# A change to a kernel

A Trainium2 kernel in Tile for eight cores. Each change is traced through the code before it is run; then its result is given, and at the end why.

## The inputs

From the reference program:

~~~python
D_MODEL = 1024
BATCH = 1
SEQ = 256
DEPTH = 2
N_MIXERS = 3
D_FF = 2816
RMS_EPS = 1e-6
S5_WIDTH = D_MODEL
S5_GROUP = 16
S5_GROUPS = S5_WIDTH // S5_GROUP
S5_STATE = 64
S5_CHUNK = 128
S5_DT_MIN = 1e-3
S5_DT_MAX = 1e-1
SB_HEAD_DIM = 64
SB_HEADS = D_MODEL // SB_HEAD_DIM
SB_BLOCK = 128
LRU_WIDTH = D_MODEL
LRU_BLOCK_WIDTH = 256
LRU_BLOCKS = LRU_WIDTH // LRU_BLOCK_WIDTH
LRU_CONV = 4
LRU_C = 8.0
N_S5 = len(range(0, DEPTH, N_MIXERS))
N_SB = len(range(1, DEPTH, N_MIXERS))
N_LRU = len(range(2, DEPTH, N_MIXERS))
kernel_name = "hybrid_s5_stickbreak_rglru_macaron"
~~~

The reference program's inputs, by name, type and shape, before any split over the cores:

~~~text
x: bfloat16 [1, 256, 1024]
ffn1_norm: bfloat16 [2, 1024]
ffn1_w_in: bfloat16 [2, 1024, 5632]
ffn1_w_out: bfloat16 [2, 2816, 1024]
mix_norm: bfloat16 [2, 1024]
ffn2_norm: bfloat16 [2, 1024]
ffn2_w_in: bfloat16 [2, 1024, 5632]
ffn2_w_out: bfloat16 [2, 2816, 1024]
final_norm: bfloat16 [1024]
s5_w_in: bfloat16 [1, 1024, 1024]
s5_lam_re: bfloat16 [1, 64, 64]
s5_lam_im: bfloat16 [1, 64, 64]
s5_log_dt: bfloat16 [1, 64]
s5_b_re: bfloat16 [1, 64, 64, 16]
s5_b_im: bfloat16 [1, 64, 64, 16]
s5_c_re: bfloat16 [1, 64, 16, 64]
s5_c_im: bfloat16 [1, 64, 16, 64]
s5_d: bfloat16 [1, 1024]
s5_w_out: bfloat16 [1, 1024, 2048]
sb_w_qkv: bfloat16 [1, 1024, 3072]
sb_w_out: bfloat16 [1, 1024, 1024]
lru_w_in: bfloat16 [0, 1024, 2048]
lru_conv_w: bfloat16 [0, 4, 1024]
lru_conv_b: bfloat16 [0, 1024]
lru_w_a: bfloat16 [0, 4, 256, 256]
lru_b_a: bfloat16 [0, 4, 256]
lru_w_x: bfloat16 [0, 4, 256, 256]
lru_b_x: bfloat16 [0, 4, 256]
lru_lambda: bfloat16 [0, 1024]
lru_w_out: bfloat16 [0, 1024, 1024]
~~~

## The kernel

This version passes the check below. Parts that the changes do not touch are left out, as marked.

~~~python
import math
from concourse import mybir
import concourse.bass as bass
AF = mybir.ActivationFunctionType
ALU = mybir.AluOpType
AX = mybir.AxisListType
BF = mybir.dt.bfloat16
F32 = mybir.dt.float32
ALL = ("core_a", "core_b", "hbm")
D = 1024
EPS = 1e-6
HT = 128
NEG = -1.0e30
MAGIC = 12582912.0
E_ = mybir.EngineType
ENG = {E_.PE, E_.SP, E_.DVE, E_.Activation, E_.Pool}
def input_shard_spec():
    return {
        "x": (None, None, ALL),
        "ffn1_norm": (None, ALL),
        "ffn2_norm": (None, ALL),
        "mix_norm": (None, ALL),
        "final_norm": (ALL,),
        "ffn1_w_out": (None, ALL, None),
        "ffn2_w_out": (None, ALL, None),
        "s5_w_in": (None, None, ALL),
        "s5_lam_re": (None, ALL, None),
        "s5_lam_im": (None, ALL, None),
        "s5_log_dt": (None, ALL),
        "s5_b_re": (None, ALL, None, None),
        "s5_b_im": (None, ALL, None, None),
        "s5_c_re": (None, ALL, None, None),
        "s5_c_im": (None, ALL, None, None),
        "s5_d": (None, ALL),
        "sb_w_out": (None, None, ALL),
    }
def kernel(tc, ins, outs):
    nc = tc.nc
    out = outs[0]
    DEP = mybir.DependencyInfo(mybir.DependencyClass.Sync, mybir.DependencyReason.DATA)
    def after(later, earlier):
        if earlier is not None:
            tc.add_manual_dep(later.ins, earlier.ins.name, DEP, reason="pace loads")
    with tc.sbuf_pool(name="cst", bufs=1) as cp, tc.sbuf_pool(name="wrk", bufs=2) as wp, tc.psum_pool(
        name="ps", bufs=1
    ) as pp, tc.manual_schedule(engines=ENG):
        def sb(shape, dt, name):
            return cp.tile(shape, dt, name=name)
        def tmp(shape, dt, name, bufs=2):
            return wp.tile(shape, dt, name=name, tag=name, bufs=bufs)
        def big(shape, name):
            n = math.prod(shape[1:])
            t = wp.tile([128, 264], F32, name=name, tag="big", bufs=11)[:, :n]
            if len(shape) == 3:
                return t.rearrange("p (a b) -> p a b", a=shape[1])
            if len(shape) == 4:
                return t.rearrange("p (a b c) -> p a b c", a=shape[1], b=shape[2])
            return t
        def ps_mm(shape=(128, 2, 128), dt=F32):
            return pp.tile(list(shape), dt, name="mm", tag="mm", bufs=3)
        def ps_pt(shape=(128, 4, 128), dt=F32):
            return pp.tile(list(shape), dt, name="pt", tag="pt", bufs=2)
        def ps_sm(shape=(128, 128), dt=F32):
            return pp.tile(list(shape), dt, name="sm", tag="sm", bufs=2)
        def ps_st(shape=(128, 128), dt=F32):
            return pp.tile(list(shape), dt, name="st", tag="st", bufs=1)
        names = ["x"]
        for nm in ("f0", "s5", "f1", "f2", "sb", "f3"):
            names += [nm + "_p", nm + "_h"]
        hnames = ["x"] + [nm + "_h" for nm in ("f0", "s5", "f1", "f2", "sb", "f3")]
        rx = {}
        for n in names:
            for s in range(2):
                rx[n, s] = sb([128, 8, HT], BF, f"rx_{n}_{s}")
        rs = {}
        rse = {}
        for n in hnames:
            for s in range(2):
                rse[n, s] = sb([128, 9, 1], F32, f"rs_{n}_{s}")
                rs[n, s] = rse[n, s][:, 0:8]
                if n == "x":
                    nc.vector.memset(rse[n, s][:, 8], EPS)
        nsem = len(rx) + len(rs)
        xin = sb([128, 2, 128], BF, "xin")
        gb1 = sb([128, 2], BF, "gb1")
        gb = sb([128, 8], BF, "gb")
        G_F1, G_MX, G_F2, G_FIN = 0, 2, 4, 6
        nc.scalar.dma_start(out=xin[:], in_=ins["x"][0].rearrange("(s t) f -> t s f", s=2))
        pid = nc.sync.partition_id()
        with nc.allow_non_contiguous_dma(reason="small"):
            nc.scalar.dma_start(out=gb1[:], in_=ins["ffn1_norm"].rearrange("l p -> p l"))
        ones = sb([128, 128], F32, "ones")
        nc.vector.memset(ones[:], 1.0)
        dz = sb([128, 512], BF, "dz")
        nc.vector.memset(dz[:], 0.0)
        identf = sb([128, 128], F32, "identf")
        nc.gpsimd.affine_select(
            out=identf[:], in_=ones[:], compare_op=ALU.is_equal, fill=0.0, base=0, pattern=[[-1, 128]], channel_multiplier=1
        )
        identb = sb([128, 128], BF, "identb")
        nc.vector.tensor_copy(identb[:], identf[:])
        onesb = sb([128, 1], BF, "onesb")
        nc.vector.memset(onesb[:], 1.0 / D)
        nhalf = sb([128, 1], F32, "nhalf")
        nc.vector.memset(nhalf[:], -0.5)
        gf = sb([128, 8], F32, "gf")
        gh = sb([128, 8], F32, "gh")
        gx = sb([128, 1], F32, "gx")
        dum = sb([128, 1], F32, "dum")
        def table(func):
            nc.scalar.activation(out=dum[:], in_=nhalf[:], func=func)
        def warm(ps, n, w=512):
            for _ in range(n):
                nc.tensor.matmul(ps[:, 0:w], lhsT=dz[:, 0:128], rhs=dz[:, 0:w], start=True, stop=True)
        win, wout = [], []
        for i in range(3):
            win.append(sb([128, 2, 8, 352], BF, f"win{i}"))
            wout.append(sb([128, 3, D], BF, f"wout{i}"))
        win.append(win[0])
        wout.append(wout[0])
        s5win = sb([128, 8, 128], BF, "s5win")
        s5wout = sb([128, 2, 8, 128], BF, "s5wout")
        wqkv = sb([128, 3, 8, 128], BF, "wqkv")
        sbwo = sb([128, 8, 128], BF, "sbwo")
        wsrc = [
            (ins["ffn1_w_in"], ins["ffn1_w_out"], 0),
            (ins["ffn2_w_in"], ins["ffn2_w_out"], 0),
            (ins["ffn1_w_in"], ins["ffn1_w_out"], 1),
            (ins["ffn2_w_in"], ins["ffn2_w_out"], 1),
        ]
        def ld_win(i, g, h):
            w, _, l = wsrc[i]
            return nc.sync.dma_start(
                out=win[i][:, g, 4 * h : 4 * h + 4, :],
                in_=w[l, 512 * h : 512 * h + 512, bass.ds(pid * 352 + 2816 * g, 352)].rearrange("(k p) f -> p k f", p=128),
            )
        def ld_wout(i, part):
            _, w, l = wsrc[i]
            if part == 0:
                return nc.sync.dma_start(
                    out=wout[i][:, 0:2, :], in_=w[l, 0:256, :].rearrange("(k p) f -> p k f", p=128)
                )
            return nc.sync.dma_start(out=wout[i][0:96, 2, :], in_=w[l, 256:352, :])
        def ld_cols(dst, src):
            return nc.sync.dma_start(out=dst, in_=src.rearrange("(k p) f -> p k f", p=128))
        def loads_ffn(i):
            return [(lambda g=g, h=h: ld_win(i, g, h)) for g in range(2) for h in range(2)] + [
                (lambda p=p: ld_wout(i, p)) for p in range(2)
            ]
# ... lines 150 to 156 left out
        BL = sb([128, 2, 4, 4, 2, 16], BF, "p_BL")
        WX = sb([128, 2, 4, 4, 128], BF, "p_WX")
        def small_a():
            with nc.allow_non_contiguous_dma(reason="small"):
                for g in range(2):
                    nc.scalar.dma_start(
                        out=ldt[64 * g : 64 * g + 64, :],
                        in_=ins["s5_log_dt"][0].rearrange("(k g) -> g k", g=2)[g][None, :].broadcast_to([64, 4]),
                    )
                nc.scalar.dma_start(out=lre[:], in_=ins["s5_lam_re"][0].rearrange("(k g) s -> (g s) k", g=2))
                nc.scalar.dma_start(out=lim[:], in_=ins["s5_lam_im"][0].rearrange("(k g) s -> (g s) k", g=2))
        def small_b():
            with nc.allow_non_contiguous_dma(reason="small"):
                for t, n in ((cre, "s5_c_re"), (cim, "s5_c_im")):
                    nc.gpsimd.dma_start(
                        out=t[:], in_=ins[n][0].rearrange("g h s -> (g h) s").unsqueeze(1).broadcast_to([128, 2, 64])
                    )
        def small_c():
            with nc.allow_non_contiguous_dma(reason="small"):
                nc.sync.dma_start(out=bre[:], in_=ins["s5_b_re"][0].rearrange("(k g) s h -> (g s) k h", g=2))
                nc.sync.dma_start(out=bim[:], in_=ins["s5_b_im"][0].rearrange("(k g) s h -> (g s) k h", g=2))
        def small_d():
            with nc.allow_non_contiguous_dma(reason="small"):
                nc.sync.dma_start(out=gb[:, 2:4], in_=ins["mix_norm"].rearrange("l p -> p l"))
                nc.sync.dma_start(out=gb[:, 4:6], in_=ins["ffn2_norm"].rearrange("l p -> p l"))
                nc.sync.dma_start(out=gb[:, 6:7], in_=ins["final_norm"].rearrange("(p o) -> p o", o=1))
                nc.sync.dma_start(
                    out=growb[:], in_=ins["final_norm"].rearrange("(o p) -> o p", o=1).broadcast_to([128, 128])
                )
                nc.sync.dma_start(out=gb[:, 7:8], in_=ins["s5_d"][0].rearrange("(p o) -> p o", o=1))
# ... lines 187 to 192 left out
        def pool_consts():
            for lo, n, st_ in ((0, 5, 1), (5, 8, 4), (13, 9, 32)):
                nc.gpsimd.iota(
                    it[:, lo : lo + n],
                    pattern=[[st_, n]],
                    base=0,
                    channel_multiplier=0,
                    allow_small_or_imprecise_dtypes=True,
                )
        def pool_consts1():
            nc.gpsimd.memset(WX[:, 1].rearrange("p b c d -> p (b c d)"), 0.0)
        def pool_consts2():
            nc.gpsimd.affine_select(
                out=mk[:], in_=ones[:, 0:8], compare_op=ALU.is_ge, fill=0.0, base=0, pattern=[[-16, 8]], channel_multiplier=1
            )
            nc.gpsimd.affine_select(
                out=mk[:], in_=mk[:], compare_op=ALU.is_ge, fill=0.0, base=15, pattern=[[16, 8]], channel_multiplier=-1
            )
            nc.gpsimd.memset(dec[:], 0.0)
        def gains():
            nc.vector.tensor_copy(gf[:, 0:2], gb1[:])
            nc.vector.tensor_copy(gf[:, 2:8], gb[:, 2:8])
            nc.vector.tensor_scalar(gh[:], gf[:], 0.5, None, ALU.mult)
        queue = []
        def ld_s5wout(v):
            return ld_cols(s5wout[:, v], ins["s5_w_out"][0, :, bass.ds(pid * 128 + D * v, 128)])
        L1, L2, L3 = loads_ffn(1), loads_ffn(2), loads_ffn(3)
        def ld_qkv(v):
            return ld_cols(wqkv[:, v], ins["sb_w_qkv"][0, :, bass.ds(pid * 128 + D * v, 128)])
        queue += [lambda: ld_s5wout(1), L1[0], lambda: ld_s5wout(0)] + L1[1:] + L2[:4]
        queue += [lambda: ld_qkv(0)] + L2[4:] + [L3[0], lambda: ld_qkv(1), L3[1], lambda: ld_qkv(2), L3[2]]
        queue += [lambda: ld_cols(sbwo[:], ins["sb_w_out"][0])] + L3[3:]
        def pace(gate, n):
            for _ in range(n):
                if queue:
                    after(queue.pop(0)(), gate)
        groups = [list(range(8))]
        with tc.collective(
            replica_groups=groups, shared_outs=[t[:] for t in rx.values()] + [t[:] for t in rs.values()], sems=nsem
        ) as cc:
            sems = list(cc.sems)
            def allgather(dst, src):
                sem = sems.pop(0)
                inc = cc.remote_dma_broadcast_einops(dst, src, remote_sem=sem, repeat="R p f -> S p R f")
                cc.wait_inc(sem, inc, acquire=[dst])
            def alltoall(dst, src):
                sem = sems.pop(0)
                inc = cc.remote_dma_broadcast_einops(dst, src, remote_sem=sem, rearrange="R p S f -> S p R f")
                cc.wait_inc(sem, inc, acquire=[dst])
            hP = [None, None]
            hgP = [None, None]
            rstd = [None, None]
            rb = [None, None]
            sqs = [None, None]
            def fin_a(s, dve=False):
                sq = tmp([128, HT], BF, "sq")
                if dve:
                    i = nc.vector.tensor_tensor(out=sq[:], in0=hP[s][:], in1=hP[s][:], op=ALU.mult)
                else:
                    i = nc.scalar.activation(out=sq[:], in_=hP[s][:], func=AF.Square)
                sqs[s] = sq
                return i
            def fin_b(s, name):
                st = ps_st()
                nc.tensor.matmul(st[:, 0:1], lhsT=sqs[s][:], rhs=onesb[:], start=True, stop=True)
                ms = sb([128, 1], F32, f"ms_{name}_{s}")
                i = nc.vector.tensor_copy(ms[:], st[:, 0:1])
                allgather(rs[name, s], ms[:])
                return i
            def fin_c(s, gnext):
                if gnext is not None:
                    t = tmp([128, HT], F32, "hgP", 4)
                    nc.scalar.activation(out=t[:], in_=hP[s][:], func=AF.Copy, scale=gf[:, gnext : gnext + 1])
                    hgP[s] = t
            rstf = [None, None]
            def stats(s, name, dt=BF, mid=None, both=False):
                a = tmp([128, 1], F32, "st_a", 4)
                nc.vector.tensor_reduce(out=a[:], in_=rse[name, s][:, :, 0], op=ALU.add, axis=AX.X)
                if mid:
                    mid()
                r = tmp([128, 1], dt, "rstd" if dt == F32 else "rstdb", 4)
                nc.gpsimd.tensor_tensor(out=r[:], in0=a[:], in1=nhalf[:], op=ALU.pow)
                rstd[s] = r
                if both:
                    r = tmp([128, 1], F32, "rstd", 4)
                    nc.gpsimd.tensor_tensor(out=r[:], in0=a[:], in1=nhalf[:], op=ALU.pow)
                    rstf[s] = r
            def bcast_mm(s, st=None):
                st = st or ps_st()
                nc.tensor.matmul(
                    st[:],
                    lhsT=rstd[s][:].broadcast_to([128, 128]),
                    rhs=(identf if rstd[s].dtype == F32 else identb)[:],
                    start=True,
                    stop=True,
                )
                return st
            def bcast_r(s, st=None, act=False):
                st = st or bcast_mm(s)
                t = tmp([128, HT], F32, "rb", 4)
                if act:
                    nc.scalar.copy(t[:], st[:])
                else:
                    nc.vector.tensor_copy(t[:], st[:])
                rb[s] = t
            class FFN:
                def __init__(self, i, src, name, gcur, gnext, tiles=None):
                    self.i, self.src, self.name, self.gcur, self.gnext = i, src, name, gcur, gnext
                    self.tiles = tiles or {}
                    self.act = [None, None]
                    self.part = {}
                    self.pairs = {}
                def mm(self, s, c, gs=(0, 1), ks=range(8), bc=None):
                    m = 128 if c < 2 else 96
                    if (s, c) not in self.tiles:
                        self.tiles[s, c] = ps_mm() if c < 2 else (ps_mm((128, 128)), ps_sm())
                    ps = self.tiles[s, c]
                    hall = rx[self.src, s]
                    for g in gs:
                        o_ = ps[g][:m] if type(ps) is tuple else ps[:m, g, :]
                        for k in ks:
                            if bc is not None and k == 5:
                                self.bc = bcast_mm(bc)
                            nc.tensor.matmul(
                                o_,
                                lhsT=win[self.i][:, g, k, 128 * c : 128 * c + m],
                                rhs=hall[:, k, :],
                                start=k == 0,
                                stop=k == 7,
                                skip_group_check=True,
                            )
                def ev_a(self, s, c, mid=None, mid1=None):
                    if self.act[s] is None:
                        self.act[s] = tmp([128, 3, HT], BF, "act", 3)
                    m = 128 if c < 2 else 96
                    tv = tmp([128, 2, HT], BF, "tv", 4)
                    ps = self.tiles[s, c]
                    sl = tmp([128, HT], BF, "sl", 4)
                    def silu():
                        nc.scalar.activation(out=sl[:m], in_=tv[:m, 0, :], func=AF.Silu)
                    if c < 2:
                        nc.vector.tensor_tensor(
                            out=tv[:m], in0=ps[:m], in1=rb[s][:m].unsqueeze(1).broadcast_to([m, 2, HT]), op=ALU.mult
                        )
                        if mid1:
                            mid1()
                        silu()
                    else:
                        for g in range(2):
                            i_ = ps[g][:m] if type(ps) is tuple else ps[:m, g, :]
                            nc.vector.tensor_tensor(out=tv[:m, g], in0=i_, in1=rb[s][:m], op=ALU.mult)
                            if g == 0:
# ... lines 345 to 348 left out
                def ev_b(self, s, c):
                    m = 128 if c < 2 else 96
                    sl, tv = self.part[s, c]
                    nc.vector.tensor_tensor(out=self.act[s][:m, c, :], in0=sl[:m], in1=tv[:m, 1, :], op=ALU.mult)
                def out(self, s, mid=None, act_all=False, hook=None, pts=None, midj=3, mids=None, dve_b=1, split=False, jo=(0, 2, 4, 6, 1, 3, 5, 7)):
                    snd = tmp([128, 8, HT], BF, "psend", 2)
                    p7 = None if pts or act_all or not split else ps_sm()
                    pts = pts or [ps_pt((128, 2, 128)), ps_pt((128, 2, 128)), ps_mm(), ps_mm()]
                    def om(j, ks):
                        for k in ks:
                            kk = 128 if k < 2 else 96
                            nc.tensor.matmul(
                                p7[:] if p7 is not None and j == 7 else pts[j // 2][:, j % 2, :],
                                lhsT=wout[self.i][:kk, k, 128 * j : 128 * j + 128],
                                rhs=self.act[s][:kk, k, :],
                                start=(k == 0 and (j % 2 == 0 or (j == 7 and p7 is not None))),
                                stop=k == 2,
                                skip_group_check=True,
                            )
# ... lines 368 to 375 left out
                    for b in range(4):
# ... lines 377 to 384 left out
                        elif act_all or b != dve_b:
                            last = nc.scalar.copy(o_, pts[b][:])
                        else:
                            last = nc.vector.tensor_copy(o_, pts[b][:])
                            if hook and p7 is None:
# ... lines 390 to 392 left out
                def sum2(self, s, extra):
                    r = rx[self.name + "_p", s]
                    ps = self.sps = ps_sm()
                    for i, e in enumerate(extra):
                        nc.tensor.matmul(ps[:], lhsT=identb[:], rhs=e[:], start=i == 0, stop=False)
                    for k in range(8):
                        nc.tensor.matmul(ps[:], lhsT=identb[:], rhs=r[:, k, :], start=False, stop=k == 7)
                    return ps
                def send2(self, s, ps):
                    send = tmp([128, HT], BF, "send", 4)
                    nc.vector.tensor_scalar(send[:], ps[:], gh[:, self.gcur : self.gcur + 1], None, ALU.mult)
                    return send
                def pair(self, s):
                    r = rx[self.name + "_p", s]
                    p = tmp([128, 4, HT], BF, "pair", 2)
                    nc.vector.tensor_tensor(out=p[:], in0=r[:, 0:4, :], in1=r[:, 4:8, :], op=ALU.add)
                    self.pairs[s] = p
                def sum_t(self, s):
# ... lines 411 to 427 left out
                def sum_h(self, s, dve, mid=None):
                    h = tmp([128, HT], F32, "hP", 4)
                    nc.vector.scalar_tensor_tensor(
                        out=h[:], in0=self.sps[:], scalar=0.5, in1=hP[s][:], op0=ALU.mult, op1=ALU.add
                    )
                    hP[s] = h
                    if mid:
                        mid()
                    return fin_a(s, dve)
                def sum_a(self, s, early=False):
                    r = rx[self.name + "_p", s]
                    ps = self.sps = ps_sm()
# ... lines 440 to 444 left out
                    gcur = self.gcur
                    self.early = early
                    if early:
                        self.sum_h(s, True)
                    send = tmp([128, HT], BF, "send", 4)
                    i = nc.vector.scalar_tensor_tensor(
                        out=send[:], in0=ps[:], scalar=gh[:, gcur : gcur + 1], in1=hgP[s][:], op0=ALU.mult, op1=ALU.add
                    )
                    if early:
                        i = fin_b(s, self.name + "_h")
                    allgather(rx[self.name + "_h", s][:], send[:])
                    return i
                def sum_b(self, s, dve=False):
                    if not self.early:
                        self.sum_h(s, dve)
                    fin_c(s, self.gnext)
                def first(self, prev_a, prev_b, early=True, pre=False, nostats=False, prev_p=None):
                    if not pre:
                        if not nostats:
                            stats(0, self.src)
                        self.mm(0, 0)
                    self.mm(0, 1, (0,), bc=0)
                    bcast_r(0, self.bc)
                    self.mm(0, 1, (1,))
                    self.ev_a(0, 0, mid1=prev_p)
                    self.ev_a(0, 1)
                    if early:
                        self.mm(0, 2, (0,))
                        self.ev_b(0, 0)
                        prev_a(None)
                        self.ev_b(0, 1)
                        self.mm(0, 2, (1,))
                        prev_h, prev_c = prev_b
                        self.ev_a(0, 2, prev_h)
                        self.ev_b(0, 2)
                        prev_c()
                    else:
                        prev_a(lambda: (self.ev_b(0, 0), self.ev_b(0, 1)))
                        self.mm(0, 2)
                        prev_h, prev_c = prev_b
                        self.ev_a(0, 2, prev_h)
                        self.ev_b(0, 2)
                        prev_c()
                def rest(self, prev_fin, n, midj=3, sdt=BF):
                    pace(self.out(0, mid=prev_fin, hook=lambda: stats(1, self.src)), n[0])
                    self.mm(1, 0)
                    self.mm(1, 1, (0,), bc=1)
                    bcast_r(1, self.bc)
                    self.mm(1, 1, (1,))
                    self.ev_a(1, 0, mid1=lambda: self.pair(0))
                    self.ev_a(1, 1)
                    self.mm(1, 2, (0,))
                    self.ev_b(1, 0)
                    self.sum_a(0)
                    self.ev_b(1, 1)
                    self.mm(1, 2, (1,))
                    self.ev_a(1, 2, lambda: pace(self.sum_h(0, False), 1))
                    self.ev_b(1, 2)
                    fin_c(0, self.gnext)
                    nm = self.name + "_h"
                    pace(self.out(1, mid=lambda: fin_b(0, nm), hook=lambda: stats(0, nm, sdt), midj=midj), n[1])
# ... lines 506 to 522 left out
                def sumx_h(self, s):
                    allgather(rx[self.name + "_h", s][:], self.snd[:])
                def sumx_r(self, s):
                    h = tmp([128, HT], F32, "hP", 4)
                    nc.scalar.activation(out=h[:], in_=self.sps[:], func=AF.Copy, scale=0.5)
                    hP[s] = h
                    t = tmp([128, HT], F32, "hgP", 4)
                    nc.scalar.activation(
                        out=t[:], in_=self.sps[:], func=AF.Copy, scale=gh[:, self.gnext : self.gnext + 1]
                    )
                    hgP[s] = t
# ... lines 534 to 571 left out
                def tail_fin(self, n):
                    i = fin_b(1, self.name + "_h")
                    pace(i, n)
                    return i
            S = {}
            def s5_setup_pre():
                V = nc.vector
# ... lines 579 to 582 left out
                V.tensor_tensor(out=t2[:], in0=lim[:], in1=lim[:], op=ALU.mult)
                V.tensor_tensor(out=t1[:], in0=t1[:], in1=t2[:], op=ALU.add)
                V.reciprocal(inv[:], t1[:])
                ivr = sb([128, 4], F32, "p_ivr")
# ... lines 587 to 590 left out
            def s5_setup_0(m0, m1):
                V = nc.vector
# ... lines 593 to 600 left out
                V.tensor_tensor(out=xr[:], in0=lre[:], in1=dt[:], op=ALU.mult)
                V.tensor_scalar(xb[:], xi[:], MAGIC, MAGIC, ALU.add, ALU.subtract)
                xm = sb([128, 5, 4], F32, "p_xm")
                V.tensor_tensor(
# ... lines 605 to 620 left out
                m0()
                V.tensor_scalar(a[:, 1], a[:, 0], 0.25, None, ALU.add)
                m1()
                V.tensor_scalar(b[:], a[:], MAGIC, MAGIC, ALU.add, ALU.subtract)
                V.tensor_tensor(out=a[:], in0=a[:], in1=b[:], op=ALU.subtract)
                tr = sb([128, 2, 22, 4], F32, "p_tr")
# ... lines 627 to 629 left out
            def s5_setup_1(part):
                V = nc.vector
# ... lines 632 to 640 left out
                if part == -1:
                    lr, li = S["lr"], S["li"]
                    t = S["q"] = [sb([128, 4], F32, f"p_q{i}") for i in range(4)]
                    stt(out=t[0][:], in0=lr[:, 1], scalar=-1.0, in1=ivr[:], op0=ALU.add, op1=ALU.mult)
                    stt(out=t[1][:], in0=lr[:, 1], scalar=-1.0, in1=ivi[:], op0=ALU.add, op1=ALU.mult)
                    V.tensor_tensor(out=t[2][:], in0=li[:, 1], in1=ivi[:], op=ALU.mult)
                    V.tensor_tensor(out=t[3][:], in0=li[:, 1], in1=ivr[:], op=ALU.mult)
                    return
                lr, li, t = S["lr"], S["li"], S["q"]
                if part == 1:
                    qr = sb([128, 4], F32, "p_qr")
                    qi = sb([128, 4], F32, "p_qi")
                    V.tensor_tensor(out=qr[:], in0=t[0][:], in1=t[2][:], op=ALU.add)
                    V.tensor_tensor(out=qi[:], in0=t[3][:], in1=t[1][:], op=ALU.subtract)
                    qrb = qr[:].unsqueeze(1).broadcast_to(sh)
# ... lines 656 to 665 left out
                V.tensor_tensor(out=ber[:], in0=c[0][:], in1=c[1][:], op=ALU.subtract)
                V.tensor_tensor(out=bei[:], in0=c[2][:], in1=c[3][:], op=ALU.add)
            def s5_bb(i):
                sh4 = [128, 4, 4, 16]
                if i == 0:
                    S["bw"] = [big(sh4, f"bb{n}") for n in range(4)]
                a = S["ber" if i in (0, 2) else "bei"][:].unsqueeze(3).broadcast_to(sh4)
                b = (bre if i in (0, 3) else bim)[:].unsqueeze(1).broadcast_to(sh4)
                nc.gpsimd.tensor_tensor(out=S["bw"][i], in0=a, in1=b, op=ALU.mult)
            def s5_setup_2(part, gs=(0, 1)):
                V = nc.vector
                w = S["bw"]
                for g in gs:
                    q = slice(64 * g, 64 * g + 64)
                    if part == 1:
                        i = V.tensor_tensor(out=BL[q, 0, :, :, g, :], in0=w[0][q], in1=w[1][q], op=ALU.subtract)
                    else:
                        i = V.tensor_tensor(out=BL[q, 1, :, :, g, :], in0=w[2][q], in1=w[3][q], op=ALU.add)
                return i
            def s5_setup_n():
                nc.scalar.activation(out=S["sinp"][:, 1], in_=S["sinp"][:, 0], func=AF.Copy, scale=-1.0)
            def s5_setup_t(part):
                V = nc.gpsimd
                tr, mag = S["tr"], S["mag"]
                shp = [128, 4, 9, 8]
                def A(i):
                    return tr[:, i, 13:22].rearrange("p a k -> p k a").unsqueeze(3).broadcast_to(shp)
                def B(i):
                    return tr[:, i, 5:13].rearrange("p b k -> p k b").unsqueeze(2).broadcast_to(shp)
                def v(x):
                    return x.rearrange("p k (a b) -> p k a b", b=8)
                if part == 0:
# ... lines 698 to 701 left out
                    V.tensor_tensor(out=t[1][:], in0=A(1), in1=B(0), op=ALU.mult)
                    V.tensor_tensor(out=v(S["sinp"][:, 0]), in0=t[0][:], in1=t[1][:], op=ALU.add)
                    return
                t, cos = S.get("te"), S.get("cos")
# ... lines 706 to 709 left out
                elif part == 4:
                    V.tensor_tensor(out=v(cos[:]), in0=t[0][:], in1=t[1][:], op=ALU.subtract)
                else:
                    for j in range(2):
                        nc.scalar.copy(
# ... lines 715 to 718 left out
            def s5_setup_m():
                par = sb([128, 2], F32, "p_par")
                km = sb([128, 4], F32, "p_km")
                nc.vector.tensor_reduce(out=par[:], in_=mk[:].rearrange("p (k q) -> p q k", q=2), op=ALU.add, axis=AX.X)
                nc.vector.tensor_reduce(out=km[:], in_=mk[:].rearrange("p (k q) -> p k q", q=2), op=ALU.add, axis=AX.X)
                S.update(par=par, km=km)
            wxp = []
            def s5_setup_b(j):
                pt = (ps_mm if j else ps_sm)([128, 4, 128], BF)
                for t in range(4):
                    nc.tensor.transpose(pt[:, t, :], BL[:, j, 3 - t].rearrange("p k g h -> p (k g h)"), identb[:])
                S["pc", j] = sb([128, 4, 128], BF, f"p_pc{j}")
                return nc.scalar.copy(S["pc", j][:], pt[:])
            def s5_wx(j, k, act=False):
                q = slice(32 * k, 32 * k + 32)
                if act:
                    nc.scalar.copy(WX[q, j, :, k, :], S["pc", j][q])
                else:
                    nc.vector.tensor_copy(WX[q, j, :, k, :], S["pc", j][q])
            def s5_setup_dd():
                dd = sb([128, 128], BF, "p_dd")
                nc.vector.tensor_scalar(dd[:], identb[:], gf[:, 7:8], None, ALU.mult)
                S["dd"] = dd
            cms = []
            def s5_setup_cm(js=(0, 1)):
                for j in js:
                    c = (cre, cim)[j]
                    cm = sb([128, 2, 64], BF, f"p_cm{j}")
                    nc.vector.tensor_tensor(
                        out=cm[:], in0=c[:], in1=S["par"][:].unsqueeze(2).broadcast_to([128, 2, 64]), op=ALU.mult
                    )
                    cms.append(cm)
            def s5_setup_c():
                pt = ps_mm([128, 2, 128], BF)
                for j in range(2):
                    nc.tensor.transpose(pt[:, j, :], cms[j][:].rearrange("p a b -> p (a b)"), identb[:])
                ct = sb([128, 2, 4, 32], BF, "p_CT")
                nc.scalar.copy(ct[:].rearrange("p j a b -> p j (a b)"), pt[:])
                CT = [ct[:, j] for j in range(2)]
                nct = sb([128, 4, 32], BF, "p_nct")
                S["CT"], S["nct"] = CT, nct
            def s5_setup_nc():
                nc.scalar.activation(out=S["nct"][:], in_=S["CT"][1], func=AF.Copy, scale=-1.0)
# ... lines 762 to 775 left out
            def s5_k_ev():
                KD = S["KD"] = sb([128, 4, 128], BF, "p_KD")
                for k in range(4):
                    m = slice(32 * k, 32 * k + 32)
                    nc.scalar.activation(
                        out=KD[:, :, m], in_=S["pk"][:, :, m], func=AF.Copy, scale=S["km"][:, k : k + 1]
                    )
            def s5_d_ops(h, part, P_):
                CT = S["CT"]
                if "VV" not in S:
                    S["VV"] = sb([128, 2, 4, 4, 32], BF, "p_VV")
                VV = S["VV"]
# ... lines 788 to 793 left out
                nct = S["nct"][:].unsqueeze(1).broadcast_to(sv)
                a, b = (ct[0], ct[1]) if part == 0 else (nct, ct[0])
                return [
                    lambda: P_.tensor_tensor(out=v[0], in0=lrv, in1=a, op=ALU.mult),
# ... lines 798 to 804 left out
            def s5_u_mm(s, src, mid=None):
                hall = rx[src, s]
                ps = ps_sm() if s else ps_pt((128, 128))
                for k in range(8):
                    if k == 4 and mid:
                        mid()
                    nc.tensor.matmul(ps[:], lhsT=s5win[:, k, :], rhs=hall[:, k, :], start=k == 0, stop=k == 7)
                ups[s] = ps
            def s5_u_ev(s):
                u = tmp([128, 4, 32], BF, "u")
                nc.vector.tensor_tensor(
                    out=u[:].rearrange("p t c -> p c t"),
                    in0=ups[s][:].rearrange("p (c t) -> p c t", t=4),
                    in1=rb[s][:].rearrange("p (c t) -> p c t", t=4),
                    op=ALU.mult,
                )
                us[s] = u
# ... lines 822 to 838 left out
            def s5_xa(s, wrap=None):
# ... lines 840 to 852 left out
                def fin():
                    nc.vector.tensor_tensor(out=xi[:, :, :, 1:33], in0=a, in1=b, op=ALU.add)
                if wrap:
                    wrap(fin)
                else:
                    fin()
                xis[s] = xi
            def s5_xz():
                xis[0] = big([128, 2, 4, 33], "xs")
                nc.vector.memset(xis[0][:, :, :, 0], 0.0)
            def s5_xs(s):
                xi = xis[s]
                w = big([128, 2, 4, 33], "wst")
                nc.vector.tensor_tensor_scan(
                    w[:].rearrange("p a b c -> p (a b c)"),
                    S["dec"][:].rearrange("p a b -> p (a b)"),
                    xi[:].rearrange("p a b c -> p (a b c)"),
                    0.0,
                    ALU.mult,
                    ALU.add,
                )
                ws[s] = w
# ... lines 875 to 890 left out
            def s5_y_k(s):
                u = us[s]
                py = pys[s] = ps_mm([128, 4, 32])
                for d in range(4):
                    nc.tensor.matmul(
                        py[:, d:4, :], lhsT=S["KD"][:, d, :], rhs=u[:, 0 : 4 - d, :], start=d == 0, stop=False, skip_group_check=True
                    )
            def s5_y(s, name):
# ... lines 899 to 917 left out
                if s == 0:
                    allgather(rx[name + "_p", s][:], z[:])
                else:
                    zl.append(z)
                return i
            zl = []
            lastps = [None]
            def s5_out(s, name, gcur, mid=None):
                zall = rx[name + "_p", s]
                ps = [ps_mm((128, 128)), ps_sm()]
                for v in (1, 0):
                    for k in range(8):
                        nc.tensor.matmul(
                            ps[v][:], lhsT=s5wout[:, v, k, :], rhs=zall[:, k, :], start=k == 0, stop=k == 7
                        )
                tg = tmp([128, HT], F32, "tg")
                nc.scalar.activation(out=tg[:], in_=ps[1][:], func=AF.Tanh, scale=0.5)
                if mid:
                    mid()
                t1 = tmp([128, HT], F32, "t1")
                nc.vector.scalar_tensor_tensor(
                    out=t1[:], in0=tg[:], scalar=1.0, in1=ps[0][:], op0=ALU.add, op1=ALU.mult
                )
                send = tmp([128, HT], BF, "send", 4)
                i = nc.vector.scalar_tensor_tensor(
                    out=send[:], in0=t1[:], scalar=gh[:, gcur : gcur + 1], in1=hgP[s][:], op0=ALU.mult, op1=ALU.add
                )
                allgather(rx[name + "_h", s][:], send[:])
                lastps[0] = t1
            def s5_out_b(s, gnext):
                h = tmp([128, HT], F32, "hP", 4)
                nc.vector.scalar_tensor_tensor(
                    out=h[:], in0=lastps[0][:], scalar=0.5, in1=hP[s][:], op0=ALU.mult, op1=ALU.add
                )
                hP[s] = h
                fin_a(s)
                if gnext is not None:
                    fin_c(s, gnext)
# ... lines 956 to 959 left out
            zer = sb([128, 256], F32, "zer")
            nc.gpsimd.memset(zer[:], 0.0)
            mneg = sb([128, 128], BF, "mneg")
            def att_setup():
                nc.gpsimd.tensor_scalar(grow[:], growb[:], 0.5, None, ALU.mult)
                nc.gpsimd.tensor_scalar(ident2[:], identb[:], 2.0, None, ALU.mult)
                m = sb([128, 128], F32, "mnegf")
                nc.gpsimd.memset(m[:], NEG)
                nc.gpsimd.affine_select(
                    out=m[:], in_=m[:], compare_op=ALU.is_ge, fill=0.0, base=0, pattern=[[1, 128]], channel_multiplier=-1
                )
                nc.gpsimd.tensor_copy(mneg[:], m[:])
                for (s_, hd_), kp in kps.items():
                    nc.gpsimd.memset(kp[:, 128 * (s_ + 1) : 128 * (s_ + 1) + 1], 1.0)
            qk = [None, None]
            def att_qk(s, src, vs=(0, 1), bc=None):
                hall = rx[src, s]
                if qk[s] is None:
                    qk[s] = (ps_mm((128, 128)), ps_pt((128, 128)))
                for v in vs:
                    for k in range(8):
                        if bc == (v, k):
                            bcs["q"] = bcast_mm(s)
                        nc.tensor.matmul(
                            qk[s][v][:], lhsT=wqkv[:, v, k, :], rhs=hall[:, k, :], start=k == 0, stop=k == 7
                        )
            def att_v(s, src):
                hall = rx[src, s]
                pv = ps_sm()
                for k in range(8):
                    nc.tensor.matmul(pv[:], lhsT=hall[:, k, :], rhs=wqkv[:, 2, k, :], start=k == 0, stop=k == 7)
                pvs[s] = pv
            pvs = [None, None]
            def att_v_ev(s):
                nc.scalar.activation(out=vt[:, s, :], in_=pvs[s][:], func=AF.Copy, scale=rstf[s][:])
            def att_qk_ev(s):
                bcast_r(s, bcs["q"])
                q = tmp([128, HT], BF, "qT")
                nc.vector.tensor_tensor(out=q[:], in0=qk[s][0][:], in1=rb[s][:], op=ALU.mult)
                nc.vector.tensor_tensor(
                    out=kT[:, 128 * s : 128 * s + 128], in0=qk[s][1][:], in1=rb[s][:], op=ALU.mult
                )
                qT[s] = q
# ... lines 1003 to 1008 left out
            def att_m(s):
                nk = 128 * (s + 1)
                for hd in range(2):
                    pl = pls[s, hd] = ps_mm([128, 256])
                    nc.tensor.matmul(
                        pl[:, nk - 128 : nk], lhsT=identb[:], rhs=mneg[:], start=True, stop=False, skip_group_check=True
                    )
# ... lines 1016 to 1033 left out
            def att_s(s, hd):
                att_p(s, hd)
                att_w(s, hd)
            def att_p(s, hd):
                nk = 128 * (s + 1)
                kp, sg = aw[s, hd]
                P = tmp([128, 256], BF, "P")
                nc.vector.tensor_tensor_scan(
                    P[:, 0:nk][:, ::-1], kp[:, 1 : nk + 1][:, ::-1], zer[:, 0:nk], 1.0, ALU.mult, ALU.add
                )
                aw[s, hd].append(P)
            def att_w(s, hd):
                nk = 128 * (s + 1)
                kp, sg, P = aw[s, hd]
                w = tmp([128, 256], BF, "w", 4)
                nc.vector.tensor_tensor(out=w[:, 0:nk], in0=sg[:, 0:nk], in1=P[:, 0:nk], op=ALU.mult)
                wts[s].append(w)
            def att_o(s, name, mid=None):
# ... lines 1052 to 1057 left out
                for hd in range(2):
                    o_, i_ = wT[:, hd * nb : hd * nb + nb, :], pt[hd][:, 0:nb, :]
                    if hd == 0:
                        nc.vector.tensor_copy(o_, i_)
                    else:
                        nc.scalar.copy(o_, i_)
                if mid:
# ... lines 1065 to 1081 left out
            def att_out(s, name, gcur, mid=None):
# ... lines 1083 to 1089 left out
                i = nc.vector.scalar_tensor_tensor(
                    out=send[:], in0=ps[:], scalar=gf[:, gcur : gcur + 1], in1=hgP[s][:], op0=ALU.mult, op1=ALU.add
                )
                allgather(rx[name + "_h", s][:], send[:])
                lastps[0] = ps
            def att_out_b(s, gnext, fc=False, dve=False):
                h = tmp([128, HT], F32, "hP", 4)
                nc.vector.tensor_tensor(out=h[:], in0=lastps[0][:], in1=hP[s][:], op=ALU.add)
                hP[s] = h
                fin_a(s, dve)
                if fc:
                    fin_c(s, gnext)
            def final(s, src):
                hall = rx[src, s]
                o_ = out[0, 128 * s : 128 * s + 128, :].rearrange("t (k f) -> t k f", k=8)
                oo = tmp([128, 8, 128], BF, "oo", 2)
                na = 3
                nc.scalar.activation(out=oo[:, 0:na], in_=hall[:, 0:na], func=AF.Copy, scale=rstd[s][:])
                nc.vector.tensor_scalar(oo[:, na:8], hall[:, na:8], rstd[s][:], None, ALU.mult)
                def go(gate):
                    after(nc.sync.dma_start(out=o_[:, na:8], in_=oo[:, na:8]), gate)
                    (nc.sync if s == 0 else nc.scalar).dma_start(out=o_[:, 0:na], in_=oo[:, 0:na])
                return go
            hl = [None, None]
            def hilo(s, v):
                hi = sb([128, HT], BF, f"hi{v}{s}")
                lo = sb([128, HT], BF, f"lo{v}{s}")
                nc.gpsimd.tensor_copy(hi[:], hP[s][:])
                nc.gpsimd.tensor_tensor(out=lo[:], in0=hP[s][:], in1=hi[:], op=ALU.subtract)
                hl[s] = [hi, lo]
            small_a()
            table(AF.Exp)
            wps = ps_st((128, 512))
            warm(wps, 4)
            nc.vector.memset(BL[:], 0.0)
            nc.vector.memset(WX[:, 0].rearrange("p b c d -> p (b c d)"), 0.0)
            nc.vector.tensor_copy(gx[:], gb1[:, 0:1])
            gl = loads_ffn(0)
            for f in gl[:2]:
                f()
            pts = []
            for s in range(2):
                pt = ps_sm([128, 128], BF)
                nc.tensor.transpose(pt[:], xin[:, s, :], identb[:])
                send = tmp([128, HT], BF, "send", 4)
                snd1 = nc.vector.tensor_scalar(send[:], pt[:], gx[:], None, ALU.mult)
                allgather(rx["x", s][:], send[:])
                pts.append(pt)
            warm(wps, 3)
            x2 = []
            for s in range(2):
                sq = tmp([128, HT], BF, "sq")
                t = sb([128, HT], BF, f"x2_{s}")
                nc.vector.tensor_scalar(t[:], pts[s][:], 2.0, None, ALU.mult)
                nc.vector.scalar_tensor_tensor(out=sq[:], in0=t[:], scalar=0.25, in1=t[:], op0=ALU.mult, op1=ALU.mult)
                sqs[s] = sq
                x2.append(t)
            wps = ps_mm((128, 512))
            for s in range(2):
                ms1 = fin_b(s, "x")
            after(gl[2](), ms1)
            warm(wps, 4)
            gl[3]()
            gl[4]()
            small_c()
            gl[5]()
            small_d()
            ld_cols(s5win[:], ins["s5_w_in"][0])
            pool_consts()
            pool_consts1()
            pool_consts2()
            for n in hnames[1:]:
                for s in range(2):
                    nc.gpsimd.memset(rse[n, s][:, 8], EPS)
            f0 = FFN(0, "x", "f0", G_MX, G_F2)
            f0.tiles = {(0, c): (ps_pt((128, 2, 128)) if c < 2 else ps_sm((128, 2, 128))) for c in range(3)}
            for c in range(3):
                f0.tiles[1, c] = ps_mm()
            stats(0, "x")
            stats(1, "x")
            small_b()
            s5_setup_pre()
            for c in range(3):
                f0.mm(0, c, (0,))
            f0.mm(1, 0, (0,))
            f0.mm(1, 1, (0,))
            bc0 = bcast_mm(0)
            f0.mm(1, 2, (0,))
            bc1 = bcast_mm(1, ps_sm())
            s5_setup_0(lambda: bcast_r(0, bc0), lambda: bcast_r(1, bc1))
            for c in range(3):
                f0.mm(0, c, (1,), range(4))
            for c in range(3):
                f0.mm(0, c, (1,), range(4, 8))
            s5_setup_t(0)
            f0.ev_a(0, 0)
            f0.ev_a(0, 1)
            s5_setup_1(0)
            f0.ev_b(0, 0)
            f0.mm(1, 0, (1,))
            f0.ev_a(0, 2, lambda: f0.ev_b(0, 1))
            s5_setup_1(-1)
            f0.ev_b(0, 2)
            s5_setup_1(1)
            s5_setup_1(2)
            s5_bb(0)
            s5_bb(1)
            o0 = [ps_pt((128, 2, 128)), ps_pt((128, 2, 128)), ps_sm((128, 2, 128)), ps_sm((128, 2, 128))]
            pace(f0.out(0, pts=o0, jo=range(8)), 2)
            f0.mm(1, 1, (1,))
            f0.ev_a(1, 0)
            s5_bb(2)
            s5_bb(3)
            f0.mm(1, 2, (1,))
            f0.ev_a(1, 1)
            gains()
            f0.ev_b(1, 0)
            s5_setup_m()
            f0.ev_b(1, 1)
            f0.ev_a(1, 2)
            s5_setup_cm((0,))
            f0.ev_b(1, 2)
            s5_setup_cm((1,))
            s5_setup_2(1, (0,))
            s5_setup_t(1)
            s5_setup_t(2)
            s5_setup_t(4)
            fin_b1 = {}
            fin1 = {}
            def f0_sum(s):
                ps = f0.sum2(s, [x2[s]])
                sq = tmp([128, HT], BF, "sq")
                nc.scalar.activation(out=sq[:], in_=ps[:], func=AF.Square, scale=0.5)
                sqs[s] = sq
                send = f0.send2(s, ps)
                def fin(res=True):
                    fin_b1[s] = fin_b(s, "f0_h")
                    allgather(rx["f0_h", s][:], send[:])
                    if res:
                        fin_res()
                def fin_res():
                    sqf = tmp([128, HT], F32, "sqf")
                    nc.scalar.activation(out=sqf[:], in_=ps[:], func=AF.Copy, scale=0.5)
                    hP[s] = sqf
# ... lines 1234 to 1246 left out
            dv.extend(s5_d_ops(0, 0, nc.vector))
            dp.extend(s5_d_ops(1, 0, nc.gpsimd) + s5_d_ops(1, 1, nc.gpsimd) + s5_d_ops(0, 1, nc.gpsimd))
            pace(s5_setup_b(1), 1)
            fin1[0, "r"]()
            s5_setup_nc()
            stats(0, "f0_h")
            for k in range(2):
                s5_wx(0, k)
            s5_wx(1, 2, True)
            for i in range(4):
                dp.pop(0)()
            bcs = {}
            s5_u_mm(0, "f0_h", lambda: bcs.update(a=bcast_mm(0, ps_pt((128, 128)))))
            bcast_r(0, bcs["a"])
            s5_wx(0, 2)
            s5_u_ev(0)
            s5_wx(0, 3)
            s5_wx(1, 0)
            s5_wx(1, 1)
            s5_xz()
            s5_wx(1, 3, True)
            dv.pop(0)()
            f0_sum(1)
            s5_setup_n()
            s5_x_mm(0)
            fin1[1]()
            pace(fin_b1[1], 3)
            s5_setup_t(3)
            table(AF.Gelu_apprx_tanh)
            dp.pop(0)()
            dp.pop(0)()
            s5_xa(0, lambda f: (s5_setup_dd(), stats(1, "f0_h", mid=f)))
            s5_k_mm()
            wp_ = ps_pt((128, 512))
            warm(wp_, 1)
            s5_u_mm(1, "f0_h", lambda: bcs.update(b=bcast_mm(1)))
            bcast_r(1, bcs["b"], True)
            s5_k_ev()
            warm(wp_, 2)
            fin_c(0, G_F2)
            fin_c(1, G_F2)
            for f in dp:
                f()
            s5_xs(0)
            dv.pop(0)()
            s5_xu(0, lambda: s5_u_ev(1))
            dv.pop(0)()
            s5_x_mm(1)
            s5_y_k(0)
            pace(s5_y(0, "s5"), 3)
            s5_y_k(1)
            warm(wp_, 5)
            s5_xa(1)
            s5_xs(1)
            s5_xu(1)
            s5_out(0, "s5", G_F2)
            pace(s5_y(1, "s5"), 0)
            warm(wp_, 3)
            s5_out_b(0, G_F1 + 1)
            table(AF.Silu)
            pace(fin_b(0, "s5_h"), 3)
            allgather(rx["s5_p", 1][:], zl[0][:])
            warm(ps_mm((128, 512)), 2)
            f1 = FFN(1, "s5_h", "f1", G_F1 + 1, G_MX + 1)
            f1.first(lambda m: s5_out(1, "s5", G_F2, m), (lambda: s5_out_b(1, None), lambda: fin_c(1, G_F1 + 1)), early=False)
            f1.rest(lambda: fin_b(1, "s5_h"), (2, 1))
            att_setup()
            hilo(0, "a")
            f2 = FFN(2, "f1_h", "f2", G_MX + 1, G_F2 + 1)
            f2.first(
                lambda m: f1.sum_a(1), (lambda: pace(f1.sum_h(1, False), 1), lambda: fin_c(1, f1.gnext)), nostats=True, prev_p=lambda: f1.pair(1)
            )
            f2.rest2(lambda: f1.tail_fin(0), (1, 1, 1))
            table(AF.Sigmoid)
            att_qk(0, "f2_h", bc=(0, 6))
            att_qk_ev(0)
            att_m(0)
            att_l(0)
            att_p(0, 0)
            att_p(0, 1)
            f2.sumx(1, True)
            att_v(0, "f2_h")
            att_v_ev(0)
            att_w(0, 0)
            att_w(0, 1)
            pace(att_o(0, "sb", lambda: f2.tail_fin(0)), 1)
            f2.sumx_r(1)
            stats(1, "f2_h", both=True)
            att_qk(1, "f2_h", bc=(1, 7))
            att_qk_ev(1)
            att_m(1)
            att_out(0, "sb", G_F2 + 1)
            att_l(1, lambda: att_out_b(0, G_FIN, False, False))
            att_v(1, "f2_h")
            att_v_ev(1)
            fin_c(0, G_FIN)
            warm(ps_mm((128, 512)), 1)
            att_p(1, 0)
            pace(fin_b(0, "sb_h"), 1)
            att_p(1, 1)
            att_w(1, 0)
            att_w(1, 1)
            f3 = FFN(3, "sb_h", "f3", G_FIN, None)
            warm(ps_mm((128, 512)), 2)
            stats(0, "sb_h")
            f3.mm(0, 0, (0,))
            pace(att_o(1, "sb", lambda: f3.mm(0, 0, (1,))), 1)
            table(AF.Silu)
            pace(None, 99)
            f3.mm(0, 1, (0,))
            bcast_r(0)
            f3.mm(0, 1, (1,))
            f3.ev_a(0, 0)
            f3.ev_a(0, 1)
            f3.ev_b(0, 0)
            f3.ev_b(0, 1)
            f3.mm(0, 2, (0,))
            def f3_mid():
                f3.mm(0, 2, (1,), range(3))
                att_out(1, "sb", G_F2 + 1)
                att_out_b(1, G_FIN, False)
                f3.mm(0, 2, (1,), range(3, 8))
            f3.tiles[0, 2] = (f3.tiles[0, 2][0], ps_mm((128, 128)))
            f3.ev_a(0, 2, f3_mid)
            f3.ev_b(0, 2)
            fin_c(1, G_FIN)
            f3.rest_last(lambda: fin_b(1, "sb_h"), lambda: (hilo(0, "b"), hilo(1, "b")))
            stats(0, "f3_h", F32)
            warm(ps_mm((128, 512)), 5)
            gate1 = f3.sum_t(1)
            fn = final(0, "f3_h")
            fn(gate1)
            stats(1, "f3_h", F32)
            final(1, "f3_h")(None)
~~~

## The check

Each version is built for the chip and then run in the instruction-level simulator with its race detector on. The run must end, and the outputs must be finite and agree with the reference within bounds. A version can fail by a data race, a semaphore race, a deadlock, NaN or inf, wrong values, a read of memory that it has not written, or a refusal by the build. The simulator fills memory that was never written with NaN and refuses most reads of bytes that still belong to an earlier tile. Tile gives a tile its slot at its first write; tiles of one tag take their slots in the order in which the code first writes them, while other ready work may be reordered; a deadlock over slots is found when the kernel is built.

## Change 1, to the kernel above

~~~diff
--- before.py
+++ after.py
@@ -78,8 +78,6 @@
             for s in range(2):
                 rse[n, s] = sb([128, 9, 1], F32, f"rs_{n}_{s}")
                 rs[n, s] = rse[n, s][:, 0:8]
-                if n == "x":
-                    nc.vector.memset(rse[n, s][:, 8], EPS)
         nsem = len(rx) + len(rs)
         xin = sb([128, 2, 128], BF, "xin")
         gb1 = sb([128, 2], BF, "gb1")
@@ -266,10 +264,15 @@
                     hgP[s] = t
             rstf = [None, None]
             def stats(s, name, dt=BF, mid=None, both=False):
+                early = name in ("x", "f0_h", "s5_h", "f1_h")
                 a = tmp([128, 1], F32, "st_a", 4)
-                nc.vector.tensor_reduce(out=a[:], in_=rse[name, s][:, :, 0], op=ALU.add, axis=AX.X)
+                nc.vector.tensor_reduce(out=a[:], in_=rse[name, s][:, 0 : 8 if early else 9, 0], op=ALU.add, axis=AX.X)
                 if mid:
                     mid()
+                if early:
+                    b = tmp([128, 1], F32, "st_b", 4)
+                    nc.vector.tensor_scalar(b[:], a[:], EPS, None, ALU.add)
+                    a = b
                 r = tmp([128, 1], dt, "rstd" if dt == F32 else "rstdb", 4)
                 nc.gpsimd.tensor_tensor(out=r[:], in0=a[:], in1=nhalf[:], op=ALU.pow)
                 rstd[s] = r
@@ -1158,9 +1161,6 @@
             pool_consts()
             pool_consts1()
             pool_consts2()
-            for n in hnames[1:]:
-                for s in range(2):
-                    nc.gpsimd.memset(rse[n, s][:, 8], EPS)
             f0 = FFN(0, "x", "f0", G_MX, G_F2)
             f0.tiles = {(0, c): (ps_pt((128, 2, 128)) if c < 2 else ps_sm((128, 2, 128))) for c in range(3)}
             for c in range(3):
@@ -1311,6 +1311,9 @@
             f1.first(lambda m: s5_out(1, "s5", G_F2, m), (lambda: s5_out_b(1, None), lambda: fin_c(1, G_F1 + 1)), early=False)
             f1.rest(lambda: fin_b(1, "s5_h"), (2, 1))
             att_setup()
+            for n in hnames[4:]:
+                for s in range(2):
+                    nc.gpsimd.memset(rse[n, s][:, 8], EPS)
             hilo(0, "a")
             f2 = FFN(2, "f1_h", "f2", G_MX + 1, G_F2 + 1)
             f2.first(
~~~

### Trace

1. The hunks in order:
   - Hunk 1 removes the Vector memset of `rse["x", s][:, 8]` for s = 0, 1.
   - Hunk 2 changes `stats`. For four names the reduce covers columns 0:8, and a Vector add of EPS writes a new wrk tile, tag `st_b`, 4 bufs, [128,1] F32. Other names still reduce 0:9.
   - Hunk 3 removes twelve Pool memsets of column 8 for `hnames[1:]`.
   - Hunk 4 adds Pool memsets of column 8 for `hnames[4:]`, after `att_setup()`.

2. Which names still read column 8? `hnames` is x, f0_h, s5_h, f1_h, f2_h, sb_h, f3_h at indices 0 to 6. The slice `[4:]` gives f2_h, sb_h, f3_h, so there are six memsets. The `early` tuple holds x, f0_h, s5_h, f1_h. The two sets are complementary: no name gets EPS twice, and none is left without it.

3. The slice `0 : 8 if early else 9` parses as stop = 8 or 9. An early read is therefore [128, 8], exactly the bytes of `rs[n, s] = rse[n, s][:, 0:8]` that `allgather(rs[name, s], ms[:])` fills from eight ranks. Column 8 of the early tiles is now never written, and `stats` no longer reads it there.

4. Is a late memset too late for a reader? The printed readers of f2_h, sb_h and f3_h begin with `stats(1, "f2_h", both=True)`, then `stats(0, "sb_h")` and `stats(0, "f3_h", F32)`, all later in the code. Before `att_setup()`, `f1.rest` calls `stats(1, self.src)` on s5_h and `stats(0, nm, sdt)` on f1_h, both early names. The body of `rest2` is left out, but it is called after the memsets. Each 0:9 reduce is traced after its memset, so the Pool-to-Vector dependence is recorded in the correct direction.

5. Can a memset collide with a peer's remote write? Suppose a fast peer sent f2_h statistics while this Pool queue had not reached the memset. The remote destination is columns 0 to 7, bytes 0 to 31 of each partition row; the memset writes bytes 32 to 35. The bytes are disjoint, so no order between the two is needed. The reduce needs both, through `cc.wait_inc(sem, inc, acquire=[dst])` and the memset dependence. No semaphore or increment count changes, and `nsem` is still `len(rx) + len(rs)`.

6. Does `rse["x", s]` lose its place without a first local write? It is listed through `rs` in `shared_outs`, as the `rx` tiles are; those have no printed local write either and are filled by the broadcasts. The x columns 0:8 get theirs from `fin_b(s, "x")`, traced before `stats(0, "x")`.

7. The new add: `tensor_scalar(b[:], a[:], EPS, None, ALU.add)` has an F32 SBUF input and output starting at partition 0, with an fp32 immediate. Its Vector neighbour is the reduce that writes `a`. The Trainium skill's VectorE page warns that a reduce result used at once by the next Vector op can be read stale without a semaphore. Here `a` is a tracked tile and the read-after-write is recorded, so the generated wait closes it; no critical section surrounds it.

8. Does `mid` disturb `a`? In `stats(1, "f0_h", mid=f)`, `f` is `fin`, one tensor_tensor into `xi`. It lies between reduce and add and touches neither `a` nor `b`.

9. Slots of `st_b`: the early calls are x 0/1, f0_h 0/1, s5_h 0/1 and f1_h 0/1, eight in all. Call 1 takes slot 0, call 4 (f0_h s=1) slot 3. Call 5 (s5_h s=0) needs slot 0 back after the Pool pow of x s=0, long before in the Pool's queue. Call 8 needs f0_h s=1's pow, also earlier. No wait points forward, so there is no cycle. Growth is four tiny slots.

10. Values: the former sum was eight partials plus EPS within one reduce; now the sum of eight, then plus EPS. Only fp32 rounding can differ. `pow` with `nhalf` still gets F32 operands on Pool, and `both=True` is used only with f2_h, where `a` retains the nine-column sum.

11. The moved memsets sit between `att_setup` and `hilo(0, "a")` on Pool and need no remote data, so they cannot stall behind a later event.

12. The riskiest new access is the nine-column read of f2_h after the late memset. It closes because `for n in hnames[4:]` names exactly the non-early tiles and precedes `f2.rest2`. Left-out lines of `rest2`, `rest_last` and `sumx` are not judged. The printed lines forecast a pass.

Verdict before the run: it passes the check (chance of passing: 91 in 100).

### Result

The version passed the check.

## Why change 1 passed

A near version read memory that it had not written, or went out of bounds:

~~~text
concourse.bass_interp.WorkerFailure: Worker process crashed during simulation: 1 (exit code 1), 3 (exit code 1), 4 (exit code 1), 6 (exit code 1), 7 (exit code 1)
Worker 1 raised RuntimeError: Attempt to read data for sbuf tensor rs_s5_h_0_135 (id: 36) accessed memory that's partially uninitialized
(The other workers' errors are in this exception's `raised`, and on stderr.)
~~~

From that version to this one:

~~~diff
--- before.py
+++ after.py
@@ -265,5 +265,5 @@
             rstf = [None, None]
             def stats(s, name, dt=BF, mid=None, both=False):
-                early = name in ("x", "f0_h")
+                early = name in ("x", "f0_h", "s5_h", "f1_h")
                 a = tmp([128, 1], F32, "st_a", 4)
                 nc.vector.tensor_reduce(out=a[:], in_=rse[name, s][:, 0 : 8 if early else 9, 0], op=ALU.add, axis=AX.X)
@@ -1312,5 +1312,5 @@
             f1.rest(lambda: fin_b(1, "s5_h"), (2, 1))
             att_setup()
-            for n in hnames[2:]:
+            for n in hnames[4:]:
                 for s in range(2):
                     nc.gpsimd.memset(rse[n, s][:, 8], EPS)
~~~

The weak point is column 8 of each `rse` tile, which held EPS and is not filled by the gather: `allgather(rs[name, s], ms[:])` lands in `rse[n, s][:, 0:8]`. The change removes the early writes of column 8, so each name must either stop reading it or have a memset before its read.

For the four names in `early = name in ("x", "f0_h", "s5_h", "f1_h")`, the read is `0 : 8 if early else 9`, eight gathered columns, and EPS comes from the added `tensor_scalar`. For the others, `for n in hnames[4:]` writes f2_h, sb_h and f3_h after `att_setup()` and before `f2.rest2`. Every printed nine-column read follows that loop.

The near version listed only x and f0_h as early and began the late loop at `hnames[2:]`. `f1.first` runs `stats(0, self.src)` with src "s5_h" before `att_setup()`, so it read nine columns with the ninth unwritten. The message names `rs_s5_h_0_135` as partially uninitialized, which fits. Adding s5_h and f1_h to the tuple removes those reads. The rule that unwritten bytes may as a rule not be read comes from the stated check and the message. Sums and EPS agree apart from fp32 rounding.

On a chip. No chip run of this version is shown, and a pass in the simulator leaves that open.

The trace in hindsight. The forecast was right. Steps 2 to 4 decided it: the tuple and `hnames[4:]` split the seven names with no overlap, and the late memsets precede the printed nine-column reads.

Step 4 names `f1.rest` as the caller before `att_setup()` but omits `f1.first`, whose `stats(0, self.src)` is the read behind the near version's message. Step 9's eighth `st_b` call, f1_h s=1, is not printed and likely sits in `rest2`; the first nine-column read of f2_h for s=0 is likewise unseen. The pass settles, for the simulator, that neither fails.

To carry over. When an initializing write is moved later or removed, list every read of those bytes by tile name in code order, including those inside helper methods such as `first`, and check that each is either narrowed or preceded by the new write.
